# LayerNorm mean of the convolution: channel tiles summed on GPSIMD, with one TensorE pass over the sum

A Trainium2 kernel in raw Bass, reviewed for correctness before it was run.

## The reference

~~~python
import math
import jax, jax.numpy as jnp
from jax import lax
import numpy as np
D_MODEL = 1024
BATCH = 1
SEQ = 512
DEPTH = 1
CHUNK = 64
Q_BLOCK = 128
SB_HEADS = 8
SB_HEAD_DIM = 64
DA_HEADS = 4
DA_HEAD_DIM = 64
SB_WIDTH = SB_HEADS * SB_HEAD_DIM
DA_WIDTH = DA_HEADS * 2 * DA_HEAD_DIM
IN_WIDTH = 3 * SB_WIDTH + 3 * DA_WIDTH
N_BRANCH = 2
ROPE_THETA = 500000.0
ROPE_DIM = DA_HEAD_DIM // 4
D_FF = ((8 * D_MODEL // 3 + 255) // 256) * 256
EPS = 1e-6
NEG_INF = -1e30
def _rmsnorm(x, g):
    xf = x.astype(jnp.float32)
    y = xf * lax.rsqrt(jnp.mean(xf * xf, axis=-1, keepdims=True) + EPS) * g.astype(jnp.float32)
    return y.astype(x.dtype)
def _heads(t, n_heads):
    b, s, _ = t.shape
    return t.reshape(b, s, n_heads, -1).transpose(0, 2, 1, 3)
def _merge_heads(t):
    b, h, s, d = t.shape
    return t.transpose(0, 2, 1, 3).reshape(b, s, h * d)
def _to_blocks(t):
    b, h, s, d = t.shape
    return t.reshape(b, h, s // Q_BLOCK, Q_BLOCK, d).transpose(2, 0, 1, 3, 4)
def _from_blocks(t):
    nb, b, h, qb, d = t.shape
    return t.transpose(1, 2, 0, 3, 4).reshape(b, h, nb * qb, d)
def _partial_rope(t):
    s = t.shape[2]
    pos = jnp.arange(s, dtype=jnp.float32)
    inv_freq = ROPE_THETA ** (-jnp.arange(0, ROPE_DIM, 2, dtype=jnp.float32) / ROPE_DIM)
    ang = pos[:, None] * inv_freq[None, :]
    cos, sin = jnp.cos(ang), jnp.sin(ang)
    tf = t.astype(jnp.float32)
    half = ROPE_DIM // 2
    x1, x2, rest = tf[..., :half], tf[..., half:ROPE_DIM], tf[..., ROPE_DIM:]
    rot = jnp.concatenate([x1 * cos - x2 * sin, x2 * cos + x1 * sin, rest], axis=-1)
    return rot.astype(t.dtype)
def _stick_breaking_attention(q, k, v):
    s_len = q.shape[2]
    nb = s_len // Q_BLOCK
    scale = q.shape[-1] ** -0.5
    kf = k.astype(jnp.float32)
    vf = v.astype(jnp.float32)
    kpos = jnp.arange(s_len)
    def one_block(args):
        qb, t0 = args
        tpos = t0 + jnp.arange(Q_BLOCK)
        mask = kpos[None, :] < tpos[:, None]
        z = jnp.einsum('bhqd,bhkd->bhqk', qb.astype(jnp.float32), kf) * scale
        log_1mb = jnp.where(mask, jax.nn.log_sigmoid(-z), 0.0)
        between = lax.cumsum(log_1mb, axis=3, reverse=True) - log_1mb
        a = jnp.where(mask, jnp.exp(jax.nn.log_sigmoid(z) + between), 0.0)
        return jnp.einsum('bhqk,bhkd->bhqd', a, vf)
    out = lax.map(one_block, (_to_blocks(q), jnp.arange(nb) * Q_BLOCK))
    return _from_blocks(out).astype(v.dtype)
def _diff_attention(q1, q2, k1, k2, v, lam):
    s_len = q1.shape[2]
    nb = s_len // Q_BLOCK
    scale = q1.shape[-1] ** -0.5
    k1f, k2f, vf = k1.astype(jnp.float32), k2.astype(jnp.float32), v.astype(jnp.float32)
    kchunk = jnp.arange(s_len) // CHUNK
    lamf = lam.astype(jnp.float32)
    def one_block(args):
        q1b, q2b, t0 = args
        tchunk = (t0 + jnp.arange(Q_BLOCK)) // CHUNK
        mask = kchunk[None, :] <= tchunk[:, None]
        s1 = jnp.einsum('bhqd,bhkd->bhqk', q1b.astype(jnp.float32), k1f) * scale
        s2 = jnp.einsum('bhqd,bhkd->bhqk', q2b.astype(jnp.float32), k2f) * scale
        p1 = jax.nn.softmax(jnp.where(mask, s1, NEG_INF), axis=-1)
        p2 = jax.nn.softmax(jnp.where(mask, s2, NEG_INF), axis=-1)
        return jnp.einsum('bhqk,bhkd->bhqd', p1 - lamf * p2, vf)
    out = lax.map(one_block, (_to_blocks(q1), _to_blocks(q2), jnp.arange(nb) * Q_BLOCK))
    return _from_blocks(out).astype(v.dtype)
def first_inputs(seed: int = 0) -> dict:
    key = jax.random.key(seed)
    ks = jax.random.split(key, 20)
    L = DEPTH
    def w(k, shape, fan_in):
        return jax.random.normal(k, shape, jnp.float32) * fan_in ** -0.5
    def gain(k, shape):
        return 1.0 + 0.02 * jax.random.normal(k, shape, jnp.float32)
    return {
        "x": jax.random.normal(ks[0], (BATCH, SEQ, D_MODEL), jnp.float32),
        "g_mix": gain(ks[1], (L, D_MODEL)),
        "w_in": w(ks[2], (L, D_MODEL, IN_WIDTH), D_MODEL),
        "g_q": gain(ks[3], (L, DA_HEAD_DIM)),
        "g_k": gain(ks[4], (L, DA_HEAD_DIM)),
        "lam_q1": 0.1 * jax.random.normal(ks[5], (L, DA_HEAD_DIM), jnp.float32),
        "lam_k1": 0.1 * jax.random.normal(ks[6], (L, DA_HEAD_DIM), jnp.float32),
        "lam_q2": 0.1 * jax.random.normal(ks[7], (L, DA_HEAD_DIM), jnp.float32),
        "lam_k2": 0.1 * jax.random.normal(ks[8], (L, DA_HEAD_DIM), jnp.float32),
        "g_sub": gain(ks[9], (L, 2 * DA_HEAD_DIM)),
        "w_branch_a": w(ks[10], (L, SB_WIDTH, D_MODEL), SB_WIDTH),
        "w_branch_b": w(ks[11], (L, DA_WIDTH, D_MODEL), DA_WIDTH),
        "w_gate": w(ks[12], (L, D_MODEL, N_BRANCH * D_MODEL), D_MODEL),
        "b_gate": 0.02 * jax.random.normal(ks[13], (L, N_BRANCH * D_MODEL), jnp.float32),
        "w_out": w(ks[14], (L, D_MODEL, D_MODEL), D_MODEL),
        "g_ffn": gain(ks[15], (L, D_MODEL)),
        "w_ffn_gate": w(ks[16], (L, D_MODEL, D_FF), D_MODEL),
        "w_ffn_up": w(ks[17], (L, D_MODEL, D_FF), D_MODEL),
        "w_ffn_down": w(ks[18], (L, D_FF, D_MODEL), D_FF),
    }
def first_block(x, g_mix, w_in, g_q, g_k, lam_q1, lam_k1, lam_q2, lam_k2, g_sub,
              w_branch_a, w_branch_b, w_gate, b_gate, w_out, g_ffn,
              w_ffn_gate, w_ffn_up, w_ffn_down):
    b, s, _ = x.shape
    for layer in range(DEPTH):
        lambda_init = 0.8 - 0.6 * math.exp(-0.3 * layer)
        h = _rmsnorm(x, g_mix[layer])
        proj = jnp.einsum('bsd,de->bse', h, w_in[layer])
        sb_q, sb_k, sb_v, da_q, da_k, da_v = jnp.split(
            proj, np.cumsum([SB_WIDTH, SB_WIDTH, SB_WIDTH, DA_WIDTH, DA_WIDTH]).tolist(), axis=-1)
        o_a = _stick_breaking_attention(_heads(sb_q, SB_HEADS), _heads(sb_k, SB_HEADS),
                                        _heads(sb_v, SB_HEADS))
        o_a = _merge_heads(o_a)
        qh = _heads(da_q, DA_HEADS)
        kh = _heads(da_k, DA_HEADS)
        vh = _heads(da_v, DA_HEADS)
        q1 = _partial_rope(_rmsnorm(qh[..., :DA_HEAD_DIM], g_q[layer]))
        q2 = _partial_rope(_rmsnorm(qh[..., DA_HEAD_DIM:], g_q[layer]))
        k1 = _partial_rope(_rmsnorm(kh[..., :DA_HEAD_DIM], g_k[layer]))
        k2 = _partial_rope(_rmsnorm(kh[..., DA_HEAD_DIM:], g_k[layer]))
        lam = (jnp.exp(jnp.sum(lam_q1[layer].astype(jnp.float32) * lam_k1[layer].astype(jnp.float32)))
               - jnp.exp(jnp.sum(lam_q2[layer].astype(jnp.float32) * lam_k2[layer].astype(jnp.float32)))
               + lambda_init)
        o_b = _diff_attention(q1, q2, k1, k2, vh, lam)
        o_b = _rmsnorm(o_b, g_sub[layer]) * (1.0 - lambda_init)
        o_b = _merge_heads(o_b.astype(x.dtype))
        gates = jax.nn.sigmoid(jnp.einsum('bsd,de->bse', h, w_gate[layer]) + b_gate[layer])
        gates = gates.reshape(b, s, N_BRANCH, D_MODEL)
        br_a = jnp.einsum('bsc,cd->bsd', o_a, w_branch_a[layer])
        br_b = jnp.einsum('bsc,cd->bsd', o_b, w_branch_b[layer])
        merged = gates[:, :, 0] * br_a + gates[:, :, 1] * br_b
        x = x + jnp.einsum('bsd,de->bse', merged, w_out[layer])
        h2 = _rmsnorm(x, g_ffn[layer])
        ff = jax.nn.silu(jnp.einsum('bsd,df->bsf', h2, w_ffn_gate[layer])) * \
            jnp.einsum('bsd,df->bsf', h2, w_ffn_up[layer])
        x = x + jnp.einsum('bsf,fd->bsd', ff, w_ffn_down[layer])
    return x
DEPTH_2 = 2
N_A_LAYERS = DEPTH_2 // 2
N_B_LAYERS = DEPTH_2 - N_A_LAYERS
CONV_WIDTH = 31
FOX_HEADS = 16
FOX_HEAD_DIM = D_MODEL // FOX_HEADS
MEM_LEN = 256
MEM_HEADS = 4
MEM_HEAD_DIM = D_MODEL // MEM_HEADS
D_FF_2 = 4 * D_MODEL
RMS_EPS = 1e-6
LN_EPS = 1e-5
def rmsnorm(x, g):
    xf = x.astype(jnp.float32)
    y = xf * lax.rsqrt(jnp.mean(xf * xf, axis=-1, keepdims=True) + RMS_EPS)
    return (y * g.astype(jnp.float32)).astype(x.dtype)
def layernorm(x, g, b):
    xf = x.astype(jnp.float32)
    mu = jnp.mean(xf, axis=-1, keepdims=True)
    var = jnp.mean(jnp.square(xf - mu), axis=-1, keepdims=True)
    y = (xf - mu) * lax.rsqrt(var + LN_EPS)
    return (y * g.astype(jnp.float32) + b.astype(jnp.float32)).astype(x.dtype)
def conformer_conv(h, w_pw1, b_pw1, w_dw, b_dw, ln_g, ln_b, w_pw2, b_pw2):
    u = h @ w_pw1 + b_pw1
    a, gate = jnp.split(u, 2, axis=-1)
    u = a * jax.nn.sigmoid(gate)
    u = lax.conv_general_dilated(
        u, w_dw[:, None, :].astype(u.dtype),
        window_strides=(1,), padding=[(CONV_WIDTH - 1, 0)],
        dimension_numbers=("NWC", "WIO", "NWC"),
        feature_group_count=D_MODEL) + b_dw
    u = jax.nn.silu(layernorm(u, ln_g, ln_b))
    return u @ w_pw2 + b_pw2
def fox_attention(h, w_q, w_o, k, v, c_bhs):
    B, S, _ = h.shape
    nb = S // Q_BLOCK
    q = (h @ w_q).reshape(B, nb, Q_BLOCK, FOX_HEADS, FOX_HEAD_DIM).transpose(1, 0, 2, 3, 4)
    c_q = c_bhs.reshape(B, FOX_HEADS, nb, Q_BLOCK).transpose(2, 0, 1, 3)
    key_pos = jnp.arange(S)
    scale = 1.0 / math.sqrt(FOX_HEAD_DIM)
    def block(args):
        qi, ci, i = args
        s = jnp.einsum("bqhd,bkhd->bhqk", qi, k).astype(jnp.float32) * scale
        s = s + (ci[..., :, None] - c_bhs[:, :, None, :])
        q_pos = i * Q_BLOCK + jnp.arange(Q_BLOCK)
        mask = key_pos[None, :] <= q_pos[:, None]
        s = jnp.where(mask[None, None], s, -jnp.inf)
        p = jax.nn.softmax(s, axis=-1)
        return jnp.einsum("bhqk,bkhd->bqhd", p.astype(v.dtype), v)
    out = lax.map(block, (q, c_q, jnp.arange(nb)))
    out = out.transpose(1, 0, 2, 3, 4).reshape(B, S, D_MODEL)
    return out @ w_o
def memory_cross_attention(h, mem_n, w_q, w_k, w_v, w_o):
    B, S, _ = h.shape
    q = (h @ w_q).reshape(B, S, MEM_HEADS, MEM_HEAD_DIM)
    k = (mem_n @ w_k).reshape(B, MEM_LEN, MEM_HEADS, MEM_HEAD_DIM)
    v = (mem_n @ w_v).reshape(B, MEM_LEN, MEM_HEADS, MEM_HEAD_DIM)
    s = jnp.einsum("bshd,bmhd->bhsm", q, k).astype(jnp.float32) / math.sqrt(MEM_HEAD_DIM)
    p = jax.nn.softmax(s, axis=-1)
    o = jnp.einsum("bhsm,bmhd->bshd", p.astype(v.dtype), v).reshape(B, S, D_MODEL)
    return o @ w_o
def sqrelu_mlp(h, w1, w2):
    return jnp.square(jax.nn.relu(h @ w1)) @ w2
def second_inputs(seed: int = 0) -> dict:
    key = jax.random.key(seed)
    ks = iter(jax.random.split(key, 40))
    def nrm(shape, scale):
        return jax.random.normal(next(ks), shape, jnp.float32) * scale
    def gain(shape):
        return 1.0 + nrm(shape, 0.05)
    D = D_MODEL
    return {
        "x": nrm((BATCH, SEQ, D), 1.0),
        "mem": nrm((BATCH, MEM_LEN, D), 1.0),
        "norm_mix_g": gain((DEPTH_2, D)),
        "norm_mem_g": gain((DEPTH_2, D)),
        "norm_memsrc_g": gain((DEPTH_2, D)),
        "norm_ff_g": gain((DEPTH_2, D)),
        "mem_wq": nrm((DEPTH_2, D, D), D ** -0.5),
        "mem_wk": nrm((DEPTH_2, D, D), D ** -0.5),
        "mem_wv": nrm((DEPTH_2, D, D), D ** -0.5),
        "mem_wo": nrm((DEPTH_2, D, D), 0.5 * D ** -0.5),
        "ff_w1": nrm((DEPTH_2, D, D_FF_2), D ** -0.5),
        "ff_w2": nrm((DEPTH_2, D_FF_2, D), 0.5 * D_FF_2 ** -0.5),
        "conv_pw1_w": nrm((N_A_LAYERS, D, 2 * D), D ** -0.5),
        "conv_pw1_b": nrm((N_A_LAYERS, 2 * D), 0.02),
        "conv_dw_w": nrm((N_A_LAYERS, CONV_WIDTH, D), CONV_WIDTH ** -0.5),
        "conv_dw_b": nrm((N_A_LAYERS, D), 0.02),
        "conv_ln_g": gain((N_A_LAYERS, D)),
        "conv_ln_b": nrm((N_A_LAYERS, D), 0.02),
        "conv_pw2_w": nrm((N_A_LAYERS, D, D), 0.5 * D ** -0.5),
        "conv_pw2_b": nrm((N_A_LAYERS, D), 0.02),
        "kv_norm_g": gain((D,)),
        "kvf_w": nrm((D, 2 * D + FOX_HEADS), D ** -0.5),
        "fgate_b": 3.0 + nrm((FOX_HEADS,), 0.5),
        "fox_wq": nrm((N_B_LAYERS, D, D), D ** -0.5),
        "fox_wo": nrm((N_B_LAYERS, D, D), 0.5 * D ** -0.5),
        "final_norm_g": gain((D,)),
    }
def second_block(x, mem, norm_mix_g, norm_mem_g, norm_memsrc_g, norm_ff_g,
              mem_wq, mem_wk, mem_wv, mem_wo, ff_w1, ff_w2,
              conv_pw1_w, conv_pw1_b, conv_dw_w, conv_dw_b, conv_ln_g, conv_ln_b,
              conv_pw2_w, conv_pw2_b,
              kv_norm_g, kvf_w, fgate_b, fox_wq, fox_wo, final_norm_g):
    B, S, D = x.shape
    k = v = c_bhs = None
    for l in range(DEPTH_2):
        if l == N_A_LAYERS:
            hk = rmsnorm(x, kv_norm_g)
            kvf = hk @ kvf_w
            k = kvf[..., :D].reshape(B, S, FOX_HEADS, FOX_HEAD_DIM)
            v = kvf[..., D:2 * D].reshape(B, S, FOX_HEADS, FOX_HEAD_DIM)
            log_f = jax.nn.log_sigmoid((kvf[..., 2 * D:] + fgate_b).astype(jnp.float32))
            c_bhs = jnp.cumsum(log_f, axis=1).transpose(0, 2, 1)
        h = rmsnorm(x, norm_mix_g[l])
        if l < N_A_LAYERS:
            a = l
            x = x + conformer_conv(h, conv_pw1_w[a], conv_pw1_b[a], conv_dw_w[a], conv_dw_b[a],
                                   conv_ln_g[a], conv_ln_b[a], conv_pw2_w[a], conv_pw2_b[a])
        else:
            bl = l - N_A_LAYERS
            x = x + fox_attention(h, fox_wq[bl], fox_wo[bl], k, v, c_bhs)
        h = rmsnorm(x, norm_mem_g[l])
        mem_n = rmsnorm(mem, norm_memsrc_g[l])
        x = x + memory_cross_attention(h, mem_n, mem_wq[l], mem_wk[l], mem_wv[l], mem_wo[l])
        h = rmsnorm(x, norm_ff_g[l])
        x = x + sqrelu_mlp(h, ff_w1[l], ff_w2[l])
    return rmsnorm(x, final_norm_g)
def setup_inputs(seed=0):
    out = dict(first_inputs(seed))
    for name, value in second_inputs(seed + 1).items():
        if name != "x":
            out[name + "_2"] = value
    return out
def reference(
    x, g_mix, w_in, g_q, g_k, lam_q1, lam_k1, lam_q2, lam_k2, g_sub, w_branch_a, w_branch_b,
    w_gate, b_gate, w_out, g_ffn, w_ffn_gate, w_ffn_up, w_ffn_down, mem_2, norm_mix_g_2,
    norm_mem_g_2, norm_memsrc_g_2, norm_ff_g_2, mem_wq_2, mem_wk_2, mem_wv_2, mem_wo_2, ff_w1_2,
    ff_w2_2, conv_pw1_w_2, conv_pw1_b_2, conv_dw_w_2, conv_dw_b_2, conv_ln_g_2, conv_ln_b_2,
    conv_pw2_w_2, conv_pw2_b_2, kv_norm_g_2, kvf_w_2, fgate_b_2, fox_wq_2, fox_wo_2,
    final_norm_g_2,
):
    x = first_block(
        x, g_mix, w_in, g_q, g_k, lam_q1, lam_k1, lam_q2, lam_k2, g_sub, w_branch_a, w_branch_b,
        w_gate, b_gate, w_out, g_ffn, w_ffn_gate, w_ffn_up, w_ffn_down,
    )
    return second_block(
        x, mem_2, norm_mix_g_2, norm_mem_g_2, norm_memsrc_g_2, norm_ff_g_2, mem_wq_2, mem_wk_2,
        mem_wv_2, mem_wo_2, ff_w1_2, ff_w2_2, conv_pw1_w_2, conv_pw1_b_2, conv_dw_w_2,
        conv_dw_b_2, conv_ln_g_2, conv_ln_b_2, conv_pw2_w_2, conv_pw2_b_2, kv_norm_g_2, kvf_w_2,
        fgate_b_2, fox_wq_2, fox_wo_2, final_norm_g_2,
    )
_drawn_inputs = setup_inputs
def setup_inputs(seed=0):
    import zlib
    import numpy as np
    out = dict(_drawn_inputs(seed))
    spreads = {}
    factors = {'g_mix': 2.729,
     'g_q': 4.988,
     'g_k': 6.311,
     'lam_q1': 8.0,
     'lam_k2': 3.271,
     'g_sub': 5.567,
     'b_gate': 8.0,
     'g_ffn': 4.05,
     'norm_mix_g_2': 4.217,
     'norm_mem_g_2': 8.0,
     'norm_memsrc_g_2': 8.0,
     'conv_pw1_b_2': 8.0,
     'conv_dw_b_2': 5.806,
     'conv_ln_g_2': 3.746,
     'conv_ln_b_2': 8.0,
     'conv_pw2_b_2': 3.119,
     'kv_norm_g_2': 7.291,
     'norm_ff_g_2': 3.988}
    for name, (base, spread) in spreads.items():
        noise = np.random.default_rng([zlib.crc32(name.encode()), seed]).standard_normal(out[name].shape)
        drawn = base * np.exp(spread * noise) if base else spread * noise
        out[name] = __import__('jax').numpy.asarray(drawn.astype(out[name].dtype))
    for name, factor in factors.items():
        out[name] = (out[name] * factor).astype(out[name].dtype)
    return out
~~~

## The kernel before

This version passed the check below.

Parts that the change does not touch are left out, as marked.

~~~python
from contextlib import ExitStack
import numpy as np
import concourse.bass as bass
from concourse import mybir
P = 128
T = 512
D = 1024
KD = D // P
QB = T // P
MEM = 256
MB = MEM // P
FF1 = 2816
FF1_TILES = FF1 // P
FF2_GROUPS = 4
SBW = 512
PAIRS = SBW // P
FOX_PAIRS = D // P
FOX_HEADS = 16
MEM_HEADS = 4
TAPS = 31
SUM_TAPS = 12
SUM_TAPS_LAST = 8
PAD = TAPS - 1
PE_TAPS_LAST = 9
EPS = 1e-6
LN_EPS = 1e-5
NEG = -1e30
LAMBDA_INIT = 0.2
# ... lines 29 to 32 left out
ALU = mybir.AluOpType
ACT = mybir.ActivationFunctionType
AX = mybir.AxisListType
VECTORS = [("g_mix", 8), ("g_ffn", 8), ("norm_mix_g_2", 16), ("norm_mem_g_2", 16),
# ... lines 37 to 39 left out
COL = {}
# ... lines 41 to 47 left out
TAP_COL = 2 * P
VEC_COLS = 4 * P
# ... lines 50 to 110 left out
TOTAL = 8 * PAIRS + 8 + 8 + 8 + 2 * FF1_TILES + 3 * 8 + 2 * KD + 8 + 2 * (16 + 8 * 2 * FF2_GROUPS) \
# ... lines 112 to 125 left out
PACKED = [name for name, _ in VECTORS] + ["g_q", "g_k", "conv_dw_w_2"]
def pick(x, i):
    if isinstance(i, int):
        return x[:, i]
# ... lines 130 to 134 left out
def span(x, start, size):
    return x[:, start:start + size] if isinstance(start, int) else x[:, bass.ds(start, size)]
def build(nc, A, out, stop=None):
    with ExitStack() as ctx:
        BASE = (nc.sbuf_base + 63) // 64 * 64
        def at(name, kb, shape, dt=F32):
            return nc.alloc_sbuf_tensor_at("m_" + name, shape, dt, offset=BASE + int(kb * 1024))
        X = at("x", 0, [P, KD, T])
        HH = at("h_hi", 16, [P, KD, T], F32R)
        HL = at("h_lo", 32, [P, KD, T], F32R)
        RAW = at("raw", 48, [P, 2, KD, P])
        WH = at("w_hi", 56, [P, 2, KD, P], F32R)
        WL = at("w_lo", 64, [P, 2, KD, P], F32R)
        XN = at("x_rows", 80, [P, QB, D])
        GATES = at("gates", 80, [P, 16, T])
        OAH = at("oa_hi", 112, [P, PAIRS, T], F32R)
        OAL = at("oa_lo", 120, [P, PAIRS, T], F32R)
        OBH = at("ob_hi", 128, [P, PAIRS, T], F32R)
        OBL = at("ob_lo", 136, [P, PAIRS, T], F32R)
        FH = at("f_hi", 80, [P, 8, T], F32R)
        FL = at("f_lo", 96, [P, 8, T], F32R)
        SG = at("f_gate", 112, [P, 2, T])
        F = at("f_full", 116, [P, 2, T])
        MN = [at("mn0", 112, [P, KD, MEM]), at("mn1", 72, [P, KD, MEM])]
        MW = [at(f"mem_w{i}", kb, [P, KD, P]) for i, kb in enumerate((128, 132, 136, 140, 106, 190))]
        CV = at("conv", 80, [P, KD, T])
        UP = at("padded", 96, [P, PAD + T])
        DIAG = at("tap_diagonals", 99, [P, PE_TAPS_LAST, P])
        MROWS = at("mem_rows", 186, [P, MB, D])
        CA = at("conv_a", 186, [P, T])
        CG = at("conv_g", 188, [P, T])
        PROD = [at(f"tap_product{i}", 120 + 2 * i, [P, T]) for i in range(4)]
        SUMS = [at(f"tap_sum{i}", 182 + 2 * i, [P, T]) for i in range(2)]
        LG = at("ln_sq", 194, [P, T])
        LY = at("ln_y", 196, [P, T])
        WHM = at("w_hi_more", 24, [P, 2, KD, P], F32R)
        WLM = at("w_lo_more", 40, [P, 2, KD, P], F32R)
        OH = at("o_hi", 112, [P, KD, T], F32R)
        OL = at("o_lo", 128, [P, KD, T], F32R)
        MQ = at("mem_q", 80, [P, 8, T])
        YG = at("y_gained", 16, [P, KD, T])
        YR = at("y_rows", 112, [P, QB, D])
        LAST_SQ = at("last_sq", 144, [P, T])
        HKH = at("hk_hi", 112, [P, KD, T], F32R)
        HKL = at("hk_lo", 128, [P, KD, T], F32R)
        MEM_HOME = at("mem_w_hi", 96, [P, 2, KD, P], F32R), at("mem_w_lo", 104, [P, 2, KD, P], F32R)
        FOX_HOME = at("fox_w_hi", 112, [P, 2, KD, P], F32R), at("fox_w_lo", 120, [P, 2, KD, P], F32R)
        FOH = at("fox_o_hi", 80, [P, KD, T], F32R)
        FOL = at("fox_o_lo", 96, [P, KD, T], F32R)
        KT = [at(f"mem_k{i}", 144 + 16 * i, [P, KD, MEM]) for i in range(2)]
        MV = [at(f"mem_v{i}", 152 + 16 * i, [P, MB, D]) for i in range(2)]
        MGH = at("merged_hi", 144, [P, KD, T], F32R)
        MGL = at("merged_lo", 160, [P, KD, T], F32R)
        MX = at("mem_cols", 144, [P, KD, MEM])
        ACCM = at("mem_sumsq", 152, [P, MEM])
        RSM = at("mem_rs", 153, [P, MEM])
        LATER = at("later", 144, [P, P])
        BEFORE = at("before", 144.5, [P, P])
        HALF_MEAN = at("half_mean", 145, [P, P])
        COS = at("cos", 146, [P, T])
        SIN = at("sin", 148, [P, T])
        P1 = at("da_p1", 164, [P, 2, T])
        P2 = at("da_p2", 168, [P, 2, T])
        SQD = at("da_sq", 172, [P, 2, T])
        BLOCKS = [P * t * (t + 1) // 2 for t in range(QB + 1)]
        PC = at("da_pc", 72, [P, BLOCKS[QB]])
# ... lines 201 to 204 left out
        QN, KN, VN, Q, K, V, ON = staging("a", 150)
        QR, KR = at("da_q_turned", 178, [P, T]), at("da_k_turned", 182, [P, T])
        FQN, FKN, FVN, FQ, FK, FV, FON = staging("fox", 144)
        CP = at("fox_c", 158, [P, T], BF16)
        FQH, FQL, FKH, FKL = (at(f"fox_{n}", 72 + 2 * i, [P, T], F32R) for i, n in
                              enumerate(["q_hi", "q_lo", "k_hi", "k_lo"]))
        ACC = at("sumsq", 176, [P, T])
        SQ = at("sq", 178, [P, T])
        RS = at("rs", 180, [P, T])
        H32 = at("h_full", 182, [P, 2, T])
        SB_PARTS = ((0, T), (T, 2 * P), (T + 2 * P, T))
        SB_AT = (0, T, P, T + 2 * P)
        SB_IN = ((0, 0), (1, 0), (0, P), (2, 0))
        SB_KB = ((176, 171, 169), (178, 184.5, 182))
        SP = [[at(f"sb_softplus{e}{g}", SB_KB[e][g], [P, SB_PARTS[g][1]]) for g in range(3)] for e in range(2)]
        SPL = [[at(f"sb_sp_lo{e}{g}", SB_KB[e][g], [P, SB_PARTS[g][1]], F32R) for g in range(3)] for e in range(2)]
        T1 = [at(f"sb_t{e}", kb, [P, 10 * P]) for e, kb in enumerate((191, 164))]
        SPH = [at(f"sb_sp_hi{e}", kb, [P, 10 * P], F32R) for e, kb in enumerate((191, 164))]
        AT = [at(f"sb_a{e}", kb, [P, 10 * P]) for e, kb in enumerate((96, 72))]
        MINUS_ONES = at("minus_ones", 77, [P, P], F32R)
        MINUS_FROM = at("minus_from", 77.5, [P, P], F32R)
        QH, KH, QL, KL = ([at(f"a_{n}{i}", kb[i], [P, T], F32R) for i in range(2)] for n, kb in
                          (("q_hi", (156, 78)), ("k_hi", (158, 102)), ("q_lo", (172, 104)), ("k_lo", (174, 106))))
        Z_ORDER = (((0, 3), (1, 3)), ((0, 1), (1, 0)), ((0, 2), (1, 2)), ((1, 1), (0, 0)))
        BANK_ORDER = ((0, 2, 2), (1, 2, 2), (1, 0, 6), (0, 0, 8), (0, 1, 8), (1, 1, 8))
        ZS = [at(f"sb_scores{e}", kb, [P, 10 * P]) for e, kb in enumerate((128, 133))]
        UNSEEN = at("unseen", 184, [P, P], BF16)
        PT = at("da_pt", 186, [P, 2, T])
# ... lines 233 to 235 left out
        RSD = [RSD0, RSD1]
        ST = at("stats", 199, [P, 64])
        SEL = at("fox_sel", 186, [P, FOX_PAIRS, P], BF16)
        FP = at("fox_p", 190, [P, 2, T])
        FPT = [at(f"fox_pt{i}", kb, [P, 2 * T]) for i, kb in enumerate((194, 182))]
        FOX_TURNS = ((0, 1), (2, 3), (4,), (5,), (6,), (7,))
        FOX_PT_AT = ((0, 0), (0, P), (0, 2 * P), (0, 4 * P), (1, 0), (1, 3 * P), (0, 0), (0, T))
# ... lines 243 to 245 left out
        LF = at("log_f", 190, [P, 4, T])
        LFT = at("log_f_rows", 188, [P, QB, P])
        MP = at("mem_p", 186, [P, 2, MEM])
        MPT = at("mem_pt", 188, [P, 2, MEM])
        MON = at("mem_o", 190, [P, QB, MEM])
        CON = at("con", 200, [P, 4, P])
        NAR = at("narrow", 202, [P, 3, P], BF16)
        VEC = at("vec", 202.75, [P, VEC_COLS])
        SMALL = at("small", 204.75, [P, 64])
        DIAG_RS = at("rs_diagonals", 190, [P, QB, P])
        LAMS = at("lams", 186, [P, 4, 64])
        IDENT, MEAN, ONES, UPTO = (CON[:, i, :] for i in range(4))
        IDENTB, NEG_CHUNK, NEG_CAUSAL = (NAR[:, i, :] for i in range(3))
        LAM, GSUB, FGB, EPSC, EPSL = (SMALL[:, i:i + 1] for i in range(5))
        BANKS = [ctx.enter_context(nc.psum_tensor(f"bank{i}", [P, 512], F32)) for i in range(8)]
        GB = BANKS[0:2]
        SBK = BANKS[2:6]
        OB, TR = BANKS[6], BANKS[7]
# ... lines 264 to 271 left out
        X_BANKS = SBK + [OB, TR] + SBK[0:2]
        FIRST_BANKS = [GB[0], GB[1], SBK[2], GB[1]]
        class Sems:
            def __init__(self):
                self.made = {}
            def __getattr__(self, name):
                if name not in self.made:
                    self.made[name] = ctx.enter_context(nc.semaphore(name))
# ... lines 280 to 284 left out
        W = {n: A[n].rearrange("l (k p) n -> l p k n", p=P) for n in
# ... lines 286 to 288 left out
        KVF = A["kvf_w_2"].rearrange("(k p) n -> p k n", p=P)
        block = ctx.enter_context(nc.Block())
        @block.sync
        def _(sp):
            U = Units()
# ... lines 294 to 312 left out
            w_in, w_gate = W["w_in"][0], W["w_gate"][0]
            def heads(p, first, gate, started=0):
                for j in range(started, 3):
                    unit(w_in, p * P + (first + j * SBW))
# ... lines 317 to 363 left out
            MEM_KINDS = (("mem_wk_2", 0), ("mem_wv_2", 0), ("mem_wk_2", 1))
# ... lines 365 to 374 left out
            def conv_loads(m):
# ... lines 376 to 382 left out
                for slot, (name, layer) in enumerate(MEM_KINDS):
                    sp.wait_ge(s.mem_done, slot + 1 if isinstance(m, int) else m * 3 + (slot + 1))
                    mem_load(slot, name, layer, m)
            conv_loads(0)
# ... lines 387 to 427 left out
        def _(pool):
# ... lines 429 to 452 left out
            for i, t in enumerate((LATER, BEFORE, HALF_MEAN)):
                pool.dma_start(t[:], A["first"][:, i * P:(i + 1) * P]).then_inc(s.first_in, 16)
            pool.dma_start(COS[:], A["first"][:, 3 * P:3 * P + T]).then_inc(s.first_in, 16)
            pool.dma_start(SIN[:], A["first"][:, 3 * P + T:3 * P + 2 * T]).then_inc(s.first_in, 16)
            pool.dma_start(NAR[:].bitcast(U16), A["narrow"][:, 0:3 * P].rearrange("p (a b) -> p a b", b=P))\
                .then_inc(s.first_in, 16)
# ... lines 459 to 461 left out
                for i, (e, t) in enumerate((e, t) for e in range(2) for t in (0, 2, 1, 3)):
                    g, c = SB_IN[t]
                    d = SP[e][g][:, c:c + P]
                    pool.wait_ge(s.sb_sp, p * 6 + (3 * e + g + 1))
                    pool.tensor_tensor(d, d, BEFORE[:], ALU.mult).then_inc(s.sb_spm, 1)
            def da_squares(n):
                for t, x in enumerate((QN, KN)):
                    pool.wait_ge(s.da_staged, n * 3 + (t + 1))
                    pool.tensor_tensor(SQD[:, t, :], x[:], x[:], ALU.mult).then_inc(s.da_sq, 1)
            def da_cosines(n):
                for t, (x, turned) in enumerate(((QN, s.da_qr), (KN, s.da_kr))):
                    pool.wait_ge(turned, n * 64 + 64)
                    pool.tensor_tensor(x[:], x[:], COS[:], ALU.mult).then_inc(s.da_cos, 1)
            with pool.Fori(0, PAIRS) as p:
                sb_masks(p)
            da_squares(0)
            pool.wait_ge(s.sb_sum, PAIRS * 6)
            for turned in (QR, KR):
                pool.memset(turned[:], 0.0).then_inc(s.zeroed, 1)
            da_cosines(0)
            with pool.Fori(0, PAIRS - 1) as n:
                da_squares(n + 1)
                da_cosines(n + 1)
            x_squares()
            pool.dma_start(MROWS[:], A["mem_2"][0].rearrange("(b p) d -> p b d", p=P)).then_inc(s.mem_in, 16)
            squares(MX, lambda k: pool.wait_ge(s.mem_cols, k // 2 + 1), ACCM, MEM, s.mem_sumsq)
            pool.wait_ge(s.mem_rs, 1)
            for k in range(KD):
                pool.tensor_tensor(MX[:, k, :], MX[:, k, :], RSM[:], ALU.mult).then_inc(s.mem_normed, 1)
            x_squares()
            for m in range(KD):
                total = SUMS[m % 2][:]
                for j in range(1, SUM_TAPS if m < KD - 1 else SUM_TAPS_LAST):
                    if j == 1 and m >= 2:
                        pool.wait_ge(s.cv_tile, m - 1)
                    if j > 1:
                        pool.drain()
                    pool.wait_ge(s.cv_prod, m * SUM_TAPS + j + 1)
                    pool.tensor_tensor(total, PROD[0][:] if j == 1 else total, PROD[j % 4][:], ALU.add)\
                        .then_inc(s.cv_added, 1)
            for layer in range(2):
                x_squares()
                x_squares()
                (x_squares if layer == 0 else last_squares)()
                if layer == 0:
                    pool.dma_start(SEL[:].bitcast(U16), A["heads"].rearrange("p (h m) -> p h m", m=P)).then_inc(s.sel_in, 16)
                    pool.memset(LFT[:], 0.0).then_inc(s.zeroed, 1)
        @block.scalar
        def _(act):
            U = Units()
            norms, tiles = [1], [0]
            def split(v, user=2):
                act.wait_ge(raw_in[v % 2], U.count(2 * (v // 2 + 1), 16))
                if v >= 2:
                    act.wait_ge(s.unit_done, U.count(v - user + 1))
                act.activation(WH[:, v % 2], RAW[:, v % 2], ACT.Copy).then_inc(s.w_hi, 1)
            def split_home(home, j):
                def f():
                    v = U.n + 2 + j
                    act.wait_ge(raw_in[v % 2], 32 * (v // 2 + 1))
                    act.wait_ge(s.unit_done, U.n)
                    act.activation(home[0][:, v % 2], RAW[:, v % 2], ACT.Copy).then_inc(s.w_hi, 1)
                return f
            def step(evac, before=(), split_done=False, user=2):
                for piece in before:
                    piece()
                n = U.take()
                if n + 2 < TOTAL and not split_done:
                    split(n + 2, user)
                act.wait_ge(s.unit_done, U.count(n + 1))
                if evac is not None:
                    evac(GB[n % 2], bank_free[n % 2])
            def norm(eps=EPSC, dst=None, src=TR):
                if dst is None:
                    act.wait_ge(s.ms, norms[0] + 1)
# ... lines 537 to 595 left out
            def group(evacs, pieces, splits_done=0):
                for j, e in enumerate(evacs):
                    step(e, pieces[j] if pieces else (), j < splits_done)
            def turned_v(dst, sem_in, sem_out, n, src=TR):
                def f():
                    act.wait_ge(sem_in, n + 1)
                    act.activation(dst[:].rearrange("p a b -> p (a b)"), src[:], ACT.Copy).then_inc(sem_out, 1)
                return f
            def sb_high(p):
                def oh():
                    act.wait_ge(s.sb_av, p * 2 + 2)
                    act.activation(pick(OAH, p), OB[:], ACT.Copy).then_inc(s.sb_oh, 1)
                return [] if p is None else [oh]
            def sb_constants():
# ... lines 610 to 612 left out
            def sb_split(p):
# ... lines 614 to 619 left out
                return f
            def sb_pieces(p, prev, more=True):
                def sizes():
                    for e, g, n in BANK_ORDER:
# ... lines 624 to 647 left out
                return [[sizes, logs], [lambda: log(1)] + sb_high(prev) + [high(0), high(1)],
                        [turned_v(V, s.sb_vt, s.sb_v, p, OB)] + ([sb_split(p + 1)] if more else []), [kept, exps]]
            def da_pieces(n, prev):
                def roots():
                    for t in range(2):
# ... lines 653 to 671 left out
            def da_pt(n, b):
                def f():
                    w = (b + 1) * P
                    act.wait_ge(s.da_tr, n * 4 + (b + 1))
                    act.activation(PT[:, b % 2, 0:w], TR[:, 0:w], ACT.Copy).then_inc(s.da_pt, 1)
                return f
            def squares(n):
# ... lines 679 to 686 left out
            def da_late(n):
# ... lines 688 to 694 left out
                def oh():
                    act.wait_ge(s.da_g, n + 1)
                    act.activation(pick(OBH, n), DT2[:], ACT.Copy).then_inc(s.da_oh, 1)
                return [] if n is None else [da_pt(n, QB - 1), power, root, oh]
            def lambda_exp():
# ... lines 700 to 711 left out
            with U.loop(act, 4, 2) as i:
                for j in range(2):
# ... lines 714 to 719 left out
                    def merged(bank, free):
                        act.wait_ge(s.mg_f, m + 1)
                        act.activation(pick(MGH, m), pick(GATES, m), ACT.Copy).then_inc(s.mg_hi, 1)
                    step(merged, [act.drain, sigmoids])
            def idle(units):
# ... lines 725 to 730 left out
            for tiles1 in (8, 8, 6):
                with U.loop(act, tiles1 // 2, 4) as i:
                    for j in range(2):
# ... lines 734 to 736 left out
                        def hidden(bank, free):
                            act.wait_ge(s.ff_full, i * 2 + (done + j + 1))
                            act.activation(pick(FH, i * 2 + j), F[:, j, :], ACT.Copy).then_inc(s.ff_hi, 1)
                        step(silu)
                        step(hidden)
# ... lines 742 to 760 left out
            def mem_key(layer, m, q, bank):
                act.wait_ge(s.mem_done, q + 1)
                act.activation(pick(KT[layer], m), bank[:, 0:MEM], ACT.Copy).then_inc(s.mem_out, 1)
            def mem_value(layer, m, q, bank):
                act.wait_ge(s.mem_done, q + 1)
                o = MV[layer][:, :, m * P:(m + 1) * P] if isinstance(m, int) else MV[layer][:, :, bass.ds(m * P, P)]
                act.activation(o, bank[:, 0:MEM].rearrange("p (a b) -> p a b", b=P), ACT.Copy).then_inc(s.mem_out, 1)
            def products(m, first, last, n=SUM_TAPS, beside=0):
                at_start = isinstance(m, int) and m == 0
                if first == 0:
# ... lines 771 to 815 left out
            for k in range(KD):
                act.wait_ge(s.ln_c, k + 1)
                if k >= 2:
                    act.wait_ge(s.ln_sq_used, k - 1)
                act.activation((LG, CA)[k % 2][:], CV[:, k, :], ACT.Square).then_inc(s.ln_sq, 1)
            norm(eps=EPSL, src=OB)
            for k in range(KD):
# ... lines 823 to 832 left out
            def memory_pieces(layer, n):
# ... lines 834 to 838 left out
                def pt(b):
                    act.wait_ge(s.me_tr, y + b + 1)
                    act.activation(MPT[:, b % 2, :], TR[:, 0:MEM], ACT.Copy).then_inc(s.me_pt, 1)
                def oh():
                    act.wait_ge(s.me_av, y + QB)
# ... lines 844 to 860 left out
            def mlp(gains):
                for g in range(FF2_GROUPS):
                    with U.loop(act, 4, 2) as i:
                        for j in range(2):
                            n = relus[0]
                            def hidden(bank, free):
                                act.wait_ge(s.rl_full, i * 2 + (n + j + 1))
                                act.activation(pick(FH, i * 2 + j), F[:, j, :], ACT.Copy).then_inc(s.rl_hi, 1)
                            step(hidden)
                    relus[0] += 8
# ... lines 871 to 884 left out
            for layer in range(2):
# ... lines 886 to 904 left out
                def fox_high(p):
                    def oh():
                        act.wait_ge(s.fx_av, p * 2 + 2)
                        act.activation(pick(FOH, p), OB[:], ACT.Copy).then_inc(s.fx_oh, 1)
                    return [] if p is None else [oh]
                def fox_split(p):
# ... lines 911 to 916 left out
                    return f
                def fox_pieces(p, prev, more=True):
                    def ex(x):
                        def f():
# ... lines 921 to 925 left out
                    def pt(g):
                        def f():
                            n = sum(x // 2 + 1 for x in FOX_TURNS[g])
                            act.wait_ge(s.fx_tr, p * 6 + (g + 1))
                            act.activation(fox_pt(FOX_TURNS[g][0], 0, n), TR[:, 0:n * P], ACT.Copy).then_inc(s.fx_pt, 1)
                        return f
                    return [fox_high(prev) + [ex(0), ex(1), turned_v(FV, s.fx_vt, s.fx_v, p), pt(0), ex(2), ex(3), pt(1)],
# ... lines 933 to 944 left out
            act.wait_ge(s.y_ms, 1)
            act.activation(ST[:, 40:44], TR[:, 0:QB], ACT.Sqrt, bias=EPSC).then_inc(s.y_rs, 1)
            act.wait_ge(s.y_turned, KD)
            act.wait_ge(s.y_rs, 2)
# ... lines 949 to 952 left out
        def _(dve):
            U = Units()
# ... lines 955 to 959 left out
            def split_home(home, j):
# ... lines 961 to 965 left out
                return f
            def step(evac, before=(), between=(), bank=None, split_done=False):
                for piece in before:
                    piece()
# ... lines 970 to 1046 left out
            dve.wait_ge(s.ms, 1)
            dve.tensor_copy(RS[:], TR[:]).then_inc(s.rs, 1)
            dve.drain()
            norms[0] += 1
# ... lines 1051 to 1056 left out
            def sb_rest(p):
# ... lines 1058 to 1062 left out
                return f
            def sb_pieces(p, prev, more=True):
                def softplus(e):
                    def f():
# ... lines 1067 to 1087 left out
            def da_late(n):
# ... lines 1089 to 1094 left out
                def ol():
                    dve.wait_ge(s.da_ot, n + 1)
                    dve.tensor_scalar(DT2[:], TR[:], GSUB, None, ALU.mult).then_inc(s.da_g, 1)
                    dve.drain()
                    dve.wait_ge(s.da_oh, n + 1)
# ... lines 1100 to 1103 left out
            def da_rope(n, t):
# ... lines 1105 to 1115 left out
                return f
            def da_pieces(n, prev, more=True):
                def normal(t):
                    def f():
# ... lines 1120 to 1187 left out
            with U.loop(dve, 4, 2) as i:
                for j in range(2):
                    m = i * 2 + j
                    b2 = SBK[j]
                    def merged(bank, free):
# ... lines 1193 to 1196 left out
                        dve.drain()
                        dve.tensor_tensor(a, a, c, ALU.add).then_inc(s.mg_f, 1)
                        dve.drain()
                        dve.wait_ge(s.mg_hi, m + 1)
# ... lines 1201 to 1203 left out
            def residual(m, final, bias=None, gains=(), base=0):
                def f(bank, free):
                    x = pick(X, m)
                    if bias is None:
                        dve.tensor_tensor(x, bank[:], x, ALU.add).then_inc(free, 1)
                    else:
                        dve.scalar_tensor_tensor(out=x, in0=bank[:], scalar=span(VEC[:], m + bias, 1), in1=x,
                                                 op0=ALU.add, op1=ALU.add).then_inc(free, 1)
                    if final:
                        dve.drain().then_inc(s.x_final, 1)
                return f
            def to_stream(final=True, bias=None, gains=(), pieces=None, ahead=False, third=None):
                base = highs[0]
                highs[0] += KD * len(gains)
# ... lines 1218 to 1259 left out
            DVE_TAPS = TAPS - SUM_TAPS
            def column(c):
                return VEC[:, c:c + 1]
            def taps(m, first, last):
                done = DVE_TAPS * m
                for j in range(first, last):
# ... lines 1266 to 1277 left out
            def tile_done(m, n):
# ... lines 1279 to 1284 left out
                if m == KD - 1:
                    dve.drain()
                    dve.wait_ge(s.cv_pe, 1)
                    last = dve.tensor_tensor(x, GB[0][:], x, ALU.add)
                last.then_inc(s.cv_tile, 1)
                dve.drain()
            def conv_steps(m, prev):
                cut = [0, 8, 14, DVE_TAPS]
                def gated():
                    up = UP[:, PAD:PAD + T]
                    dve.wait_ge(s.cv_sig, m + 1)
                    dve.scalar_tensor_tensor(out=up, in0=CA[:], scalar=span(VEC[:], m + COL["conv_pw1_b_2"], 1),
                                             in1=CG[:], op0=ALU.add, op1=ALU.mult).then_inc(s.cv_u, 1)
                    dve.drain()
                def chunk(j):
# ... lines 1300 to 1317 left out
            tile_done(KD - 1, TAPS - PE_TAPS_LAST - SUM_TAPS_LAST)
            dve.wait_ge(s.ln_mean, 1)
            for k in range(KD):
                dve.tensor_tensor(CV[:, k, :], CV[:, k, :], TR[:], ALU.subtract).then_inc(s.ln_c, 1)
            def ln_low(k):
                dve.wait_ge(s.ln_hi, k + 1)
# ... lines 1324 to 1412 left out
            for layer in range(2):
# ... lines 1414 to 1461 left out
                def fox_low(p):
# ... lines 1463 to 1466 left out
                    return [] if p is None else [ol]
                def fox_pieces(p, prev, more=True):
                    def mx(x):
                        def f():
# ... lines 1471 to 1511 left out
        def _(pe):
            U = Units()
# ... lines 1514 to 1548 left out
            def mean_of(acc, done):
                pe.matmul(TR[:, 0:acc.shape[1]], MEAN, acc[:], start=True, stop=True).then_inc(done, 1)
            def norm():
                pe.wait_ge(s.sumsq, norms[0] + 1)
# ... lines 1553 to 1579 left out
            def lambda_to_all():
                pe.wait_ge(s.lam, 3)
                pe.matmul(OB[:, 0:1], ONES[0:1, :], SMALL[0:1, 15:16], start=True, stop=True).then_inc(s.lam, 1)
            def plain(ready=None):
                return lambda hooks: full(HH, HL, ready, hooks)
            def turned(src, sem_in, need, sem_out, dst=TR):
                def f():
                    pe.wait_ge(sem_in, need)
# ... lines 1588 to 1590 left out
                return f
            def turned_o(src, sem_in, need, sem_out, dst=TR):
                def f():
                    pe.wait_ge(sem_in, need)
# ... lines 1595 to 1614 left out
            def merged_hooks(*parts):
# ... lines 1616 to 1619 left out
                return dict(sorted(hooks.items()))
            def sb_hooks(p, prev):
                def vt():
                    if p > 0:
# ... lines 1624 to 1642 left out
                def c(i):
                    def f():
# ... lines 1645 to 1647 left out
                        for e, t in Z_ORDER[i]:
                            block = sb_block(e, t)
                            for u in range(t, -1, -1):
# ... lines 1651 to 1653 left out
                                for part, sp in enumerate((SPH[e][:, SB_AT[u]:SB_AT[u] + w],
                                                           SPL[e][g][:, c0:c0 + w])):
                                    pe.matmul(block[:, (t - u) * P:(t + 1) * P], ones[:], sp,
                                              start=(u == t and part == 0), stop=False)
                            pe.matmul(block[:, 0:P], IDENTB, UNSEEN[:], start=False, stop=True).then_inc(s.sb_c, 1)
                    return f
                early = {-0.5: [z(0)], 0.5: [z(1)], 1: [z(2)], 1.5: [z(3)]} if p > 0 else \
# ... lines 1661 to 1684 left out
            def da_late(n):
                return {0: [da_av(n, 2), da_tr(n, 3)], 2: [da_av(n, 3)],
                        7: [turned_o(ON, s.da_on, n + 1, s.da_ot)]}
            def da_hooks(n, prev):
                def vt():
                    if isinstance(n, int) and n == 0:
# ... lines 1691 to 1694 left out
                def bd(t):
                    def f():
                        pe.wait_ge(s.da_sq, n * 2 + (t + 1))
                        if t == 0 and isinstance(n, int) and n == 0:
                            pe.wait_ge(s.sb_sum, PAIRS * 6)
                        pe.matmul(SBK[t][:], HALF_MEAN[:], SQD[:, t, :], start=True, stop=True).then_inc(s.da_ms, 1)
                    return f
                def sc(b):
# ... lines 1703 to 1830 left out
                if done == 0:
                    pe.wait_ge(s.mem_in, 16)
                    for k in range(KD // 2):
                        for i in range(2):
                            for b in range(MB):
                                last = turn(SBK[k][:, i * MEM + b * P:i * MEM + (b + 1) * P],
                                            MROWS[:, b, (2 * k + i) * P:(2 * k + i + 1) * P])
                        last.then_inc(s.mem_turned, 1)
                elif done == 8:
                    pe.wait_ge(s.mem_sumsq, 1)
                    mean_of(ACCM, s.mem_ms)
                square(FH, FL, s.ff_lo, done, tiles1)
                done += tiles1
            def mem_ready(slot, nth, q):
                pe.wait_ge(mw_in[slot], nth * 32 + 32)
                if not isinstance(q, int) or q >= 3:
                    pe.wait_ge(s.mem_out, q - 2)
            def mem_key(layer, slot, nth, q, bank):
                mem_ready(slot, nth, q)
                for k in range(KD):
                    last = pe.matmul(bank[:, 0:MEM], MW[slot][:, k, :], MN[layer][:, k, :], start=(k == 0),
                                     stop=(k == KD - 1))
                last.then_inc(s.mem_done, 1)
            def mem_value(layer, slot, nth, q, bank):
                mem_ready(slot, nth, q)
                for b in range(MB):
                    for k in range(KD):
                        last = pe.matmul(bank[:, b * P:(b + 1) * P], MN[layer][:, k, b * P:(b + 1) * P],
                                         MW[slot][:, k, :], start=(k == 0), stop=(k == KD - 1))
                last.then_inc(s.mem_done, 1)
            def conv_mean(m):
                pe.wait_ge(s.cv_tile, m + 1)
                first, last = isinstance(m, int) and m == 0, isinstance(m, int) and m == KD - 1
                return pe.matmul(TR[:], MEAN, pick(CV, m), start=first, stop=last)
            def last_taps():
                pe.wait_ge(s.cv_u, KD)
                pe.wait_ge(s.cv_diag, PE_TAPS_LAST)
                for j in range(PE_TAPS_LAST):
                    k = TAPS - PE_TAPS_LAST + j
                    mm = pe.matmul(GB[0][:], DIAG[:, j, :], UP[:, k:k + T], start=(j == 0), stop=(j == PE_TAPS_LAST - 1))
                mm.then_inc(s.cv_pe, 1)
            def conv_units(m, prev=None, before=None):
                if prev is None:
                    first_unit(HH, HL, hook=3)
                else:
                    full(HH, HL)
                full(HH, HL)
                q = 0 if prev is None else m * 3 + 3
                if prev is None:
                    pe.wait_ge(s.mn, 2 * KD)
                mem_key(0, 0, m, q, SBK[1])
                mem_value(0, 1, m, q + 1, SBK[2])
                if before is not None:
                    conv_mean(before)
                mem_key(1, 2, m, q + 2, SBK[3])
            conv_units(0)
            for j in range(3):
                mem_value(1, 3 + j, 0, 3 + j, SBK[1 + j])
            pe.wait_ge(s.rs, norms[0])
            conv_units(1, 0)
            conv_units(2, 1, 0)
            with U.loop(pe, KD - 3, 2) as i:
                conv_units(i + 3, i + 2, i + 1)
            mem_value(1, 3, 1, 27, SBK[1])
            mem_value(1, 0, KD, 28, SBK[2])
            conv_mean(KD - 2)
            last_taps()
            mem_value(1, 1, KD, 29, SBK[3])
            conv_mean(KD - 1).then_inc(s.ln_mean, 1)
            for k in range(KD):
                pe.wait_ge(s.ln_sq, k + 1)
                mm = pe.matmul(OB[:], MEAN, (LG, CA)[k % 2][:], start=(k == 0), stop=(k == KD - 1))
                mm.then_inc(s.ms if k == KD - 1 else s.ln_sq_used, 1)
            mem_value(1, 4, 1, 30, SBK[1])
            mem_value(1, 5, 1, 31, SBK[2])
            square_paired(OH, OL, s.ln_lo)
            pe.wait_ge(s.mem_out, 4 * KD)
            def memory_hooks(layer, n, first):
                y = 16 * layer + 4 * n
                def sc(b):
                    def f():
                        if b == 0:
                            pe.wait_ge(s.me_q, 8 * layer + 2 * n + 2)
                        if b >= 2:
                            pe.wait_ge(s.me_exp, y + b - 1)
                        for t in range(2):
                            last = pe.matmul(SBK[b % 2][:, 0:MEM], MQ[:, 2 * n + t, b * P:(b + 1) * P],
                                             KT[layer][:, 2 * n + t, :], start=(t == 0), stop=(t == 1))
                        last.then_inc(s.me_s, 1)
                    return f
                def tr(b):
                    def f():
                        pe.wait_ge(s.me_p, y + b + 1)
                        if y + b > 0:
                            pe.wait_ge(s.me_pt, y + b)
                        for j in range(MB):
                            last = turn(TR[:, j * P:(j + 1) * P], MP[:, b % 2, j * P:(j + 1) * P])
                        last.then_inc(s.me_tr, 1)
                    return f
                def av(b):
                    def f():
                        pe.wait_ge(s.me_pt, y + b + 1)
                        if b == 0 and 4 * layer + n > 0:
                            pe.wait_ge(s.me_out, 8 * layer + 2 * n)
                        for t, bank in enumerate((OB, SBK[2])):
# ... lines 1936 to 1967 left out
            for layer in range(2):
# ... lines 1969 to 1979 left out
                def forget_sums():
# ... lines 1981 to 1985 left out
                    last.then_inc(s.fg_sums, 1)
                def fox_hooks(p, prev):
                    def vt():
                        if not isinstance(p, int) or p > 0:
# ... lines 1990 to 2063 left out
def kernel(**inputs):
# ... lines 2065 to 2071 left out
    for name, a in (kept | constants).items():
        a = np.ascontiguousarray(a)
        arrays[f"in_{name}"] = a
        aps[name] = nc.dram_tensor(f"in_{name}", a.shape, mybir.dt.from_np(a.dtype), kind="ExternalInput").ap()
    out = nc.dram_tensor("out_x", (1, T, D), F32, kind="ExternalOutput").ap()
# ... lines 2077 to 2080 left out
~~~

## The change

The LayerNorm after the depthwise convolution needs the mean over all eight channel tiles of `CV`, which TensorE formed with eight fp32 matmuls into `TR`, spread over the convolution stages. GPSIMD now keeps a running sum of tiles 0 to 6 in a new 2 KB buffer, `TILE_SUM`, adding each tile as VectorE finishes it. TensorE multiplies that sum and the last tile by `MEAN`, two matmuls in place of eight. The waits on `cv_tile` leave the TensorE loop, so its projection and memory matmuls no longer stop for VectorE's `cv_tile`.

~~~diff
--- before.py
+++ after.py
@@ -163,8 +163,9 @@
         MROWS = at("mem_rows", 186, [P, MB, D])
         CA = at("conv_a", 186, [P, T])
         CG = at("conv_g", 188, [P, T])
         PROD = [at(f"tap_product{i}", 120 + 2 * i, [P, T]) for i in range(4)]
+        TILE_SUM = at("conv_tile_sum", 110, [P, T])
         SUMS = [at(f"tap_sum{i}", 182 + 2 * i, [P, T]) for i in range(2)]
         LG = at("ln_sq", 194, [P, T])
         LY = at("ln_y", 196, [P, T])
         WHM = at("w_hi_more", 24, [P, 2, KD, P], F32R)
@@ -488,13 +489,18 @@
             pool.wait_ge(s.mem_rs, 1)
             for k in range(KD):
                 pool.tensor_tensor(MX[:, k, :], MX[:, k, :], RSM[:], ALU.mult).then_inc(s.mem_normed, 1)
             x_squares()
+            def tile_sum(m):
+                pool.wait_ge(s.cv_tile, m + 1)
+                total = pool.tensor_tensor(TILE_SUM[:], CV[:, 0, :] if m == 1 else TILE_SUM[:], CV[:, m, :], ALU.add)
+                if m == KD - 2:
+                    total.then_inc(s.cv_sum, 1)
             for m in range(KD):
                 total = SUMS[m % 2][:]
+                if m >= 2:
+                    tile_sum(m - 1)
                 for j in range(1, SUM_TAPS if m < KD - 1 else SUM_TAPS_LAST):
-                    if j == 1 and m >= 2:
-                        pool.wait_ge(s.cv_tile, m - 1)
                     if j > 1:
                         pool.drain()
                     pool.wait_ge(s.cv_prod, m * SUM_TAPS + j + 1)
                     pool.tensor_tensor(total, PROD[0][:] if j == 1 else total, PROD[j % 4][:], ALU.add)\
@@ -1857,20 +1863,21 @@
                     for k in range(KD):
                         last = pe.matmul(bank[:, b * P:(b + 1) * P], MN[layer][:, k, b * P:(b + 1) * P],
                                          MW[slot][:, k, :], start=(k == 0), stop=(k == KD - 1))
                 last.then_inc(s.mem_done, 1)
-            def conv_mean(m):
-                pe.wait_ge(s.cv_tile, m + 1)
-                first, last = isinstance(m, int) and m == 0, isinstance(m, int) and m == KD - 1
-                return pe.matmul(TR[:], MEAN, pick(CV, m), start=first, stop=last)
+            def conv_mean():
+                pe.wait_ge(s.cv_sum, 1)
+                pe.matmul(TR[:], MEAN, TILE_SUM[:], start=True, stop=False)
+                pe.wait_ge(s.cv_tile, KD)
+                pe.matmul(TR[:], MEAN, CV[:, KD - 1, :], start=False, stop=True).then_inc(s.ln_mean, 1)
             def last_taps():
                 pe.wait_ge(s.cv_u, KD)
                 pe.wait_ge(s.cv_diag, PE_TAPS_LAST)
                 for j in range(PE_TAPS_LAST):
                     k = TAPS - PE_TAPS_LAST + j
                     mm = pe.matmul(GB[0][:], DIAG[:, j, :], UP[:, k:k + T], start=(j == 0), stop=(j == PE_TAPS_LAST - 1))
                 mm.then_inc(s.cv_pe, 1)
-            def conv_units(m, prev=None, before=None):
+            def conv_units(m, prev=None):
                 if prev is None:
                     first_unit(HH, HL, hook=3)
                 else:
                     full(HH, HL)
@@ -1879,25 +1886,22 @@
                 if prev is None:
                     pe.wait_ge(s.mn, 2 * KD)
                 mem_key(0, 0, m, q, SBK[1])
                 mem_value(0, 1, m, q + 1, SBK[2])
-                if before is not None:
-                    conv_mean(before)
                 mem_key(1, 2, m, q + 2, SBK[3])
             conv_units(0)
             for j in range(3):
                 mem_value(1, 3 + j, 0, 3 + j, SBK[1 + j])
             pe.wait_ge(s.rs, norms[0])
             conv_units(1, 0)
-            conv_units(2, 1, 0)
+            conv_units(2, 1)
             with U.loop(pe, KD - 3, 2) as i:
-                conv_units(i + 3, i + 2, i + 1)
+                conv_units(i + 3, i + 2)
             mem_value(1, 3, 1, 27, SBK[1])
             mem_value(1, 0, KD, 28, SBK[2])
-            conv_mean(KD - 2)
             last_taps()
             mem_value(1, 1, KD, 29, SBK[3])
-            conv_mean(KD - 1).then_inc(s.ln_mean, 1)
+            conv_mean()
             for k in range(KD):
                 pe.wait_ge(s.ln_sq, k + 1)
                 mm = pe.matmul(OB[:], MEAN, (LG, CA)[k % 2][:], start=(k == 0), stop=(k == KD - 1))
                 mm.then_inc(s.ms if k == KD - 1 else s.ln_sq_used, 1)
~~~

## The check

The check is the build for the chip, then a run in the instruction-level simulator with its race detector on. The run must end, and the outputs must be finite and agree with the reference within bounds. The ways it can end:

A. it passes
B. a data race: two accesses to the same memory (SBUF, PSUM or DRAM) that nothing orders, a PSUM bank conflict among them
C. a semaphore race: a wait that different increments can meet, or an increment or clear that is not ordered with a wait and can change what the wait sees
D. deadlock or hang: instructions wait on each other for ever, whether the build finds the cycle, the simulator stops, or the run times out
E. NaN or inf turns up in an output or on the way
F. wrong values: finite, but they differ from the reference by more than the check allows
G. a read of memory that was never written or still holds another tile's data, or an access out of bounds
H. the build refuses the kernel: no space, an operand or instruction that the hardware rules do not allow, or a check of the builder such as low-precision accumulation
I. the chip stops the program with an error

## The review, before the run

**Space for `TILE_SUM`.** It covers 110 to 112 KB. Live during the convolution:
- `CV` 80–96, `UP` 96–98.1, `DIAG` 99–103.5
- `MW[4]` 106–110 (8·128·4 bytes = 4 KB, ending exactly at 110)
- `MN[0]` 112–120, `PROD` 120–128

The slot is free in that phase. Three older or later tenants overlap it.
- `GATES[15]` and `FL[7]` belong to the first block. Their last accesses precede the pw1 units. Order then runs through `unit_done` to ScalarE, `cv_sig` to VectorE and `cv_tile` to GPSIMD.
- `MEM_HOME[1]` (104–112) is written by VectorE's `split_home`. `MEM_HOME[0]` lies over `UP` and `DIAG`, so the pair can only be filled after the taps. VectorE passes `dve.wait_ge(s.ln_mean, 1)` first, and `ln_mean` sits on the matmul after the one that reads `TILE_SUM`.

**Running sum.** `tile_sum(m - 1)` runs for m = 2..7, covering tiles 1..6. The first call writes `CV[0] + CV[1]`, so nothing unwritten is read. The total is tiles 0..6, and TensorE adds tile 7. Each tile counts once.

**GPSIMD read after write.** Consecutive calls have a full tap loop between them, with `pool.drain()` for every j > 1. Each in-place update therefore follows a drain.

**`CV` reads.** `tile_sum(m)` waits for `cv_tile` ≥ m + 1, and VectorE raises it on the last write of tile m. The next writer is the in-place subtraction after `ln_mean`. TensorE raises `ln_mean` only after `cv_sum`, which follows every GPSIMD read.

**`SUMS` reuse.** The old wait was `cv_tile` ≥ m − 1. The new one is ≥ m at the same m, which is stronger. VectorE has read `SUMS[m % 2]` for tile m − 2 before it is overwritten.

**Counts.** `cv_added` still gets 11 per tile and 7 for the last, since `tile_sum` does not touch it. `cv_prod` waits are unchanged. `cv_sum` gets one increment, at m = 6, for one wait of 1. `cv_tile` reaches 8 and has one producer.

**PSUM.** `TR` is written after `pe.wait_ge(s.rs, norms[0])`. The group is `start=True, stop=False`, then `start=False, stop=True`, with no other `TR` matmul between. VectorE reads it after `ln_mean`.

**Lost ordering on TensorE.** Removing `conv_mean(KD - 2)` drops a `cv_tile` ≥ 7 wait before `last_taps`. That function writes `GB[0]` and reads `UP` and `DIAG`. It keeps `cv_u` ≥ 8, which follows `cv_sig` 8 and so VectorE's evacuation of the last units. It also keeps `cv_diag`. The memory banks keep their `mem_out` waits.

**Deadlock, the least trusted place.** GPSIMD cannot start tile m's taps until VectorE finishes tile m − 1; before, its own `cv_tile` wait asked only for tile m − 2.
- ScalarE's `PROD` ring holds four products, so ScalarE cannot make its fifth product of tile m before then.
- A cycle needs VectorE to wait, before `tile_done(m - 1)`, on something ScalarE issues after that fifth product. An example is a `w_hi` of the next stage.
- `tile_done(m - 1)` itself needs only VectorE's taps, GPSIMD's sum for m − 1 and products already made.
- `UP` is single, so products of m follow `gated(m)`. If `tile_done` stands next to `gated`, nothing lies between that could block.
- The old TensorE order put `conv_mean(KD - 2)` just before `last_taps`, which fits that placement, but the VectorE schedule is not shown.
- At the end, `last_taps` precedes `conv_mean()`. So `tile_done(KD - 1)` gets `cv_pe` before TensorE waits for `cv_tile` 8.

**Numerics and rules.** Everything is fp32, and seven adds ahead of one fp32 matmul change only rounding. GPSIMD touches SBUF only. Operand shapes are [128, 512], one bank of output. All callers of `conv_units` and `conv_mean` are updated.

Chances: A 84%, B 4%, C 1%, D 7%, E 0.5%, F 1.5%, G 0.5%, H 1%, I 0.5%.

Forecast: A

## The result

The version passed the check. It also gave the right result on a Trainium2 chip.

## Which parts matter

Each of these was run through the same check:

- the change without its part at lines 492 to 496 (from `for m in range(KD):`) of the kernel before: deadlocked ("DeadlockException: Deadlock detected! / simulate(): machine quiescent with 52 timeline(s) still parked — deadlock: /   core 0 I-12565: parked on DeviceAcquire { device: Engine { engine: PE, component: WAIT_STAGE }, role: OTHER, parts: DeviceParts { mask: 65535, mode: 0 } }")

## Why

**New buffer.** `TILE_SUM = at("conv_tile_sum", 110, [P, T])` takes 110 to 112 KB. During the convolution its neighbours are `MW[4]`, which ends at 110, and `MN[0]`, which starts at 112. A base of 109 would have put the sum over weights that `mem_value(1, 4, ...)` reads (not run). Later tenants such as `MEM_HOME[1]`, `FOL` and, presumably, the MLP's `FL` come in stages past `ln_mean`. TensorE raises `ln_mean` on the matmul after the one that reads `TILE_SUM`.

**Running sum.** `tile_sum(m - 1)` is called for m = 2 to 7, so it takes tiles 1 to 6 in six adds. The first writes `CV[:, 0, :]` plus tile 1, so no unwritten byte is read. TensorE adds tile 7 with the second matmul. Each tile counts once.

**Read after write on GPSIMD.** Between two calls lies a full tap loop with `pool.drain()` for every j > 1. Each in-place add therefore starts after the previous one has drained. The adds are elementwise on the same partitions, so no Q7 core reads what another core wrote.

**Hand-over to TensorE.** `total.then_inc(s.cv_sum, 1)` hangs on the last add itself, at m == KD - 2, and `conv_mean` opens with `pe.wait_ge(s.cv_sum, 1)`. With an increment one tile earlier, nothing in the printed lines would keep TensorE from reading the sum while GPSIMD still adds tile 6: a race, unless a part left out orders them (not run).

The reduced run bears on this pair. Without the GPSIMD part nothing raises `cv_sum`, yet the wait stays in TensorE's code after `last_taps()` and `mem_value(1, 1, KD, 29, SBK[3])`. The run deadlocked with a PE instruction parked on PE's `WAIT_STAGE`, which fits a TensorE wait that never clears. The message names no semaphore, so tying it to `cv_sum` is a reading of the code.

**Order on GPSIMD.** The call for tile m - 1 stands at the top of trip m and waits for `cv_tile` ≥ m, one more than the old `pool.wait_ge(s.cv_tile, m - 1)`. In code order GPSIMD has by then issued every tap sum for tile m - 1. VectorE's `tile_done(m - 1)` needs nothing later from it as far as the printed lines go. So the stricter wait closes no cycle, and the passing run confirms that for this schedule. It also covers `SUMS[m % 2]`, last used by tile m - 2.

The near slip is calling `tile_sum(m)` at the top of trip m. GPSIMD would wait for tile m ahead of the sums that tile m is presumably built from (not run; that part of `tile_done` is left out).

**End of the convolution.** On TensorE, `last_taps()` stands before `conv_mean()`. So `cv_pe` is raised before TensorE waits for `cv_tile` ≥ KD, and `tile_done(KD - 1)`, which waits for `cv_pe`, can finish. With the two swapped, TensorE would wait on VectorE while VectorE waits on TensorE (not run).

**Subtraction in place.** VectorE's in-place subtraction from `CV` starts after its wait for `ln_mean`. That increment follows `cv_sum`, and so every GPSIMD read of `CV`.

**Not settled.** The reduced run takes the whole GPSIMD part out and restores the old wait. It does not show whether `SUMS` would be safe with neither wait, nor how much slack the stricter wait leaves ScalarE's four-deep `PROD` ring.

## On a chip

This version also gave the right result on a Trainium2 chip, so little is left open. The Trainium skill's page "GPSIMD Engine Reference" says that consecutive GPSIMD instructions are no barrier between the Q7 cores. By the code each in-place add of `TILE_SUM` stays on its own partitions and follows drains, and one correct chip run agrees without proving every timing.

## The review in hindsight

The review forecast A and was right. The deciding step was its account of the stricter GPSIMD wait: "`tile_done(m - 1)` itself needs only VectorE's taps, GPSIMD's sum for m − 1 and products already made." It joined that to the order of `last_taps()` before `conv_mean()`, and marked the VectorE schedule as not shown instead of treating it as proved.

Two small flaws, neither affecting the forecast. "Seven adds ahead of one fp32 matmul" is wrong: `tile_sum` runs for tiles 1 to 6, so there are six adds, and two matmuls accumulate into `TR`. The list of tenants of 110 to 112 KB is short. `FOL` spans 96 to 112 KB, and `FL` presumably serves again in `mlp`, whose printed lines fill its partner `FH`. Both come after `ln_mean`, so they are safe, but a full list of overlaps would have named them.

## What to carry to other kernels

When part of an accumulation moves to another engine, count which terms each side takes, and check that the hand-over increment hangs on the last add and that every reader of the sum waits for it. The two halves stand or fall together: here the consumer's wait without the producer's part deadlocked. When a wait becomes stricter, check that whatever its signal needs from the waiting engine, directly or through other engines, was issued earlier in that engine's own code order.
